# Two-layer block: mLSTM, gated delta rule, MLPs, layer norms

A Trainium2 kernel in Tile, and a series of changes to it. Each change is traced through the code, then its result is given.

The residual stream sits in SBUF as eight 128-row tiles of 544 columns, 512 prompt tokens and eight samples of four tokens. `load_w` brings in a weight block by DMA and splits it into a high and a low part, and `mm3` accumulates three products of these parts on the Tensor engine in a PSUM tile. The second layer projects units, passes each through `conv`, and runs `prepare`, `invert`, `scan`, `decode` and `update` as generators that lanes advance one step at a time between the projection matmuls. PSUM is divided into tags `g`, `a`, `s` and `t` with 3, 2, 2 and 1 banks. Tile slots and the tracked reads and writes of each tile order the engines.

## The inputs

The reference program's inputs, by name, type and shape:

~~~text
x_prompt: float32 [1, 512, 1024]
x_sample: float32 [8, 4, 1024]
state_mlstm_C: float32 [1, 8, 8, 64, 128]
state_mlstm_n: float32 [1, 8, 8, 64]
state_mlstm_m: float32 [1, 8, 8]
state_gdn_S: float32 [1, 8, 16, 128, 128]
state_gdn_conv: float32 [1, 8, 3, 4096]
a_w_in: float32 [1, 1024, 3088]
a_gate_b: float32 [1, 16]
a_norm_w: float32 [1, 1024]
a_w_out: float32 [1, 1024, 1024]
b_w_in: float32 [1, 1024, 6176]
b_conv_w: float32 [1, 4, 4096]
b_dt_bias: float32 [1, 16]
b_a_log: float32 [1, 16]
b_norm_w: float32 [1, 2048]
b_w_out: float32 [1, 2048, 1024]
mlp_w1: float32 [2, 1024, 4096]
mlp_w2: float32 [2, 4096, 1024]
ln1_g: float32 [2, 1024]
ln1_b: float32 [2, 1024]
ln2_g: float32 [2, 1024]
ln2_b: float32 [2, 1024]
~~~

## The kernel

This version passes the check below. Parts that the changes do not touch are left out, as marked.

~~~python
import math
from contextlib import ExitStack
import concourse.bass as bass
import concourse.tile as tile
from concourse import mybir
from concourse._compat import with_exitstack
from concourse.masks import make_identity
F32 = mybir.dt.float32
F32R = mybir.dt.float32r
BF16 = mybir.dt.bfloat16
AF = mybir.ActivationFunctionType
ALU = mybir.AluOpType
PSUM = bass.MemoryType.PSUM
P = 128
D = 1024
KD = D // P
TP = 512
NB = 8
TS = 4
NS = NB * TS
N = TP + NS
HN = N // 2
NCH = TP // P
HA = 8
HV = 16
FF = 4096
ALPHA = (2.0 * 2) ** 0.25
GATE_CAP = 15.0
LN_EPS = 1e-5
RMS_EPS = 1e-6
NEG = -1e30
CLAMP = -40.0
HP = 400
AHEAD = 300
BANKS = (3, 2, 2, 1)
NST = 2
NOT = 6
NU = 1
NA = 4
NX = 2
NCV = 4
NKQ = 3
NVT = 3
WBUFS = (2, 2, 2)
SPE = (0, 1)
XD = (0, 0)
WEX = (1, 2)
NK = 4
LATE = (0, -1)
ONCE = "aggtagssgggass"
WL = (1, 1)
HNX = (9, 3, 4, 2, 5, 6, 7)
HORD = (8, 9, 10, 11, 15, 14, 13, 12, 7, 6, 5, 4, 3, 2, 1, 0)
ORDER_A = "p0 s0 p1 s1 d0 y0 p2 s2 p3 s3 w0 d1 y1 w1"
ORDER = "p0 p1 p2 p3 y0 w0 p4 p5 y1 w1 p6 p7 y2 w2 y3 w3"
PERIODS = {"p0": (3, 3, 4), "y0": (5, 5, 6), "p7": (3, 3, 6)}
C_GB = 0
C_ANW = 1
C_BNW = C_ANW + 8
C_LN = C_BNW + 16
C_CW = C_LN + 64
C_DT = C_CW + 128
C_AL = C_DT + 1
C_N = C_AL + 1
# ... lines 65 to 90 left out
):
    nc = tc.nc
    V, S, G, T = nc.vector, nc.scalar, nc.gpsimd, nc.tensor
    dma = nc.sync.dma_start
    cp = ctx.enter_context(tc.tile_pool(name="cp", bufs=1))
    wp = ctx.enter_context(tc.tile_pool(name="wp", bufs=2))
    pg = ctx.enter_context(tc.tile_pool(name="pg", bufs=4, space=PSUM))
    pm = ctx.enter_context(tc.tile_pool(name="pm", bufs=2, space=PSUM))
    def r32(ap):
        return ap.bitcast(F32)
    def split(hi, lo, src):
        S.copy(hi, src)
        V.tensor_tensor(lo, src, r32(hi), op=ALU.subtract)
    def mtile(tag="a"):
        return pm.tile([P, 512], F32, tag=tag, name="pm_" + tag, bufs=BANKS["gast".index(tag)])
    wide, once = [], []
    def gtile():
        tag = "g"
        if once:
            tag = once.pop(0)
        elif wide:
            wide.append(wide.pop(0))
            tag = wide[-1]
        if tag != "g":
            return mtile(tag)[:, :HN]
        return pg.tile([P, 512], F32, tag="g", name="pg_t", bufs=BANKS[0])[:, :HN]
    HS = (slice(0, HN), slice(HN, N))
    XR = [cp.tile([P, N], F32, name=f"XR{j}") for j in range(KD)]
    XH = [cp.tile([P, N], F32R, name=f"XH{j}") for j in range(KD)]
    XL = [cp.tile([P, N], F32R, name=f"XL{j}") for j in range(KD)]
    wn, wx = [0], [None]
    class Lane:
        def __init__(self):
            self.period, self.left, self.work = 1, 1, []
        def add(self, key, steps):
            self.work.append((key, steps))
        def step(self):
            key, steps = self.work[0]
            if next(steps, self) is self:
                self.work.pop(0)
                done.add(key)
        def tick(self):
            self.left -= 1
            if self.left <= 0 and self.work:
                self.left = self.period
                self.step()
    lanes, done = [], set()
    def tick():
        for lane in lanes:
            lane.tick()
    def finish(*keys):
        while not done.issuperset(keys):
            for lane in lanes:
                if lane.work:
                    lane.step()
    def load_w(src, alloc=None):
        wn[0] += 1
        pool = wx[0] if wx[0] is not None and wn[0] % 2 else wp
        raw = pool.tile([P, KD, P], F32, tag="wraw", name="wraw", bufs=WBUFS[0])
        if alloc is None:
            wh = wp.tile([P, KD, P], F32R, tag="wh", name="wh", bufs=WBUFS[1])
            wl = wp.tile([P, KD, P], F32R, tag="wl", name="wl", bufs=WBUFS[2])
        else:
            wh, wl = alloc()
        with tc.high_priority(offset=AHEAD if lanes else 0):
            dma(raw, src)
            split(wh, wl, raw)
        return wh, wl
    def mm3(ps, h, wh, wl, xh, xl, first=True, last=True):
        n = len(xh)
        for k in range(n):
            for q, (wt, xt) in enumerate(((wh, xh), (wh, xl), (wl, xh))):
                T.matmul(
                    ps,
                    lhsT=wt[:, k, :],
                    rhs=xt[k][:, HS[h]],
                    start=first and k == 0 and q == 0,
                    stop=last and k == n - 1 and q == 2,
                )
            tick()
    def gate_w(i, wt=None):
        raw = wp.tile([P, KD, P], F32, tag="wraw", name="wraw", bufs=WBUFS[0])
        raw = raw.rearrange("p k m -> p (k m)")[:, 0:KD * 48].rearrange("p (k m) -> p k m", k=KD)
        dma(raw, wg[i])
        if wt is None:
            wt = wp.tile([P, KD, P], F32R, tag="wh", name="wh", bufs=WBUFS[1])
        V.memset(r32(wt[:, :, 48:64]), 0.0)
        split(wt[:, :, 0:48], wt[:, :, 64:112], raw)
        return wt
    def gate_mm(ps, wt, h, k):
        for q in (0, 1) if k == 0 else (1, 0):
            xt, m = ((XH, 112), (XL, 48))[q]
            T.matmul(ps[0:m], lhsT=wt[:, k, 0:m], rhs=xt[k][:, HS[h]], start=k == 0 and q == 0, stop=k == KD - 1 and q == 0)
    def projs(srcs, alloc=None, skip=2):
        ws = [load_w(src, alloc if i >= skip else None) for i, src in enumerate(srcs)]
        pss = [[None, None] for _ in srcs]
        for h in range(2):
            for i, (wh, wl) in enumerate(ws):
                pss[i][h] = gtile()
                mm3(pss[i][h], h, wh, wl, XH, XL)
        return pss
    def proj(src, alloc=None):
        return projs([src], alloc, 0)[0]
    wga, w0 = gate_w(0), load_w(wa[0])
    for j in range(KD):
        dma(XR[j], xT[:, j, :])
        split(XH[j], XL[j], XR[j])
    cst = cp.tile([P, C_N], F32, name="cst")
    dma(cst, consts)
    ident = cp.tile([P, P], F32, name="ident")
    make_identity(nc, ident)
    identb = cp.tile([P, P], BF16, name="identb")
    V.tensor_copy(identb, ident)
    hmr = cp.tile([P, 2, HV], F32R, name="hmr")
    hm = r32(hmr)
    onesr = cp.tile([P, P], F32R, name="onesr")
    ones = r32(onesr)
    def cval(v, name):
        t = cp.tile([P, 1], F32, name=name)
        V.memset(t, v)
        return t
# ... lines 212 to 214 left out
    maskw = cp.tile([P, 2, P], BF16, name="maskw")
    masks = cp.tile([P, 2, P], BF16, name="masks")
    bmask = cp.tile([P, NB], F32, name="bmask")
    dmask = cp.tile([P, HV], F32, name="dmask")
    blk = cp.tile([P, 4], F32, name="blk")
    par = cp.tile([P, 3], F32, name="par")
    bm16 = cp.tile([P, 8], F32, name="bm16")
    lvl = {i: cp.tile([P, P], BF16, name=f"lvl{i}") for i in (0, 1)}
    with tc.tile_pool(name="tmpc", bufs=1) as tp:
        z = tp.tile([P, 512], F32, name="z0")
        V.memset(z, 0.0)
        f1 = tp.tile([P, P], F32, name="f1")
        f2 = tp.tile([P, P], F32, name="f2")
# ... lines 228 to 231 left out
        b4 = tp.tile([P, P], F32, name="b4")
# ... lines 233 to 236 left out
        o1 = tp.tile([P, P], F32, name="o1")
        V.memset(o1, 1.0)
        S.copy(onesr, o1)
        rowm = tp.tile([P, 32], F32, name="rowm")
        G.affine_select(rowm, o1[:, :32], pattern=[[-4, 32]], compare_op=ALU.is_ge, fill=0.0, base=0, channel_multiplier=1)
        G.affine_select(rowm, rowm, pattern=[[4, 32]], compare_op=ALU.is_ge, fill=0.0, base=3, channel_multiplier=-1)
        V.tensor_tensor(bmask, rowm[:, 0:8], rowm[:, 8:16], op=ALU.add)
        V.tensor_tensor(bmask, bmask, rowm[:, 16:24], op=ALU.add)
        V.tensor_tensor(bmask, bmask, rowm[:, 24:32], op=ALU.add)
# ... lines 246 to 257 left out
        prev = tp.tile([P, P], F32, name="bd0")
        V.tensor_copy(prev, ident)
        for i in lvl:
            w = 2 << i
            cur = tp.tile([P, P], F32, name=f"bd{i + 1}")
# ... lines 263 to 266 left out
    class LayerNorm:
        def __init__(self, idx, last=False):
            self.idx, self.last, self.c = idx, last, [None, None]
        def place(self, bpool, big, spool, small):
            self.bpool, self.big, self.spool, self.small = bpool, big, spool, small
            return self
        def tmp(self):
            return self.spool.tile([P, HN], F32, tag=self.small[0], name="lnt", bufs=self.small[1])
        def shift(self, j, h):
            x = XR[j][:, HS[h]]
            if j == 0:
                ps = gtile()
                T.matmul(ps, lhsT=ones, rhs=x, start=True, stop=True)
                self.c[h] = self.tmp()
                S.mul(self.c[h], ps, 1.0 / P)
            V.tensor_tensor(x, x, self.c[h], op=ALU.subtract)
        def feed(self, j, h):
            x = XR[j][:, HS[h]]
            if j == 0:
                self.b = self.bpool.tile([P, 3, HN], F32, tag=self.big[0], name="lnb", bufs=self.big[1])
# ... lines 287 to 328 left out
    def add_res(j, h, ps, first):
        x = XR[j][:, HS[h]]
        V.scalar_tensor_tensor(x, x, ALPHA if first else 1.0, ps, op0=ALU.mult, op1=ALU.add)
    def out_proj(src, yh, yl, first, ln=None):
        for jj in range(4):
            wh, wl = load_w(src[jj])
            for u in range(2):
                for h in range(2):
                    ps = gtile()
                    mm3(ps, h, wh[:, 4 * u:4 * u + 4, :], wl[:, 4 * u:4 * u + 4, :], yh, yl)
                    add_res(2 * jj + u, h, ps, first)
                    if ln:
                        ln.shift(2 * jj + u, h)
    def out_proj_ln(src, yh, yl, ln, alloc, nxt=None):
        ws = [load_w(src[jj], alloc if jj in WEX else None) for jj in range(4)]
        start = nxt() if nxt else None
        def part(ps, h, j, k0, k1):
            wh, wl = ws[j // 2]
            u = 4 * (j % 2)
            mm3(ps, h, wh[:, u + k0:u + k1, :], wl[:, u + k0:u + k1, :], yh[k0:k1], yl[k0:k1], k0 == 0, k1 == 4)
# ... lines 349 to 366 left out
    def mlp(layer, ln, nxt=None):
        with ExitStack() as hx:
            hp, hw, hr = (hx.enter_context(tc.tile_pool(name=f"{nm}{layer}", bufs=1, reuse_waits="tile"))
# ... lines 370 to 372 left out
            def extra():
                return tuple(hw.tile([P, KD, P], F32R, tag="wx", name="wx", bufs=4) for _ in range(2))
            for f in range(2):
                hid = {m: hp.tile([P, 2, N], F32R, tag=f"h{m}", name=f"h{m}") for m in HORD}
# ... lines 377 to 379 left out
                for m in range(16):
                    pss = first[m] if m < len(first) else proj(w1[layer, f * 16 + m])
                    a = hr.tile([P, N], F32, tag="relu", name="relu", bufs=2)
# ... lines 383 to 396 left out
                else:
# ... lines 398 to 410 left out
                    out_proj_ln(w2c[layer], hh[12:16], hl[12:16], ln, extra,
                                nxt and (lambda: nxt(lambda: hp.tile([P, KD, P], F32R, tag=f"h{spare.pop(0)}", name="wn"))))
            wx[0] = None
            wide.clear()
    def softplus(tile, out, x, r):
        u, w, l, e = (tile("sp_" + nm)[r, :] for nm in "uwle")
        S.activation(u, x, AF.Abs)
        S.activation(u, u, AF.Exp, scale=-1.0)
        V.tensor_scalar(w, u, 1.0, None, op0=ALU.add)
        S.activation(l, w, AF.Ln)
        S.activation(e, l, AF.Exp, scale=-1.0)
        V.scalar_tensor_tensor(w, w, -1.0, u, op0=ALU.add, op1=ALU.subtract)
        V.tensor_tensor(w, w, e, op=ALU.mult)
        V.tensor_tensor(l, l, w, op=ALU.subtract)
        V.scalar_tensor_tensor(out, x, 0.0, l, op0=ALU.max, op1=ALU.add)
    def sigmoid_chain(t, src):
        if src is not None:
            V.tensor_scalar(t, src, CLAMP, None, op0=ALU.max)
        S.activation(t, t, AF.Exp, scale=-1.0)
        S.activation(t, t, AF.Ln, bias=1.0)
        S.activation(t, t, AF.Exp, scale=-1.0)
    def rstd(out, in_, scale):
        S.activation(out, in_, AF.Ln, bias=eps_rms, scale=scale)
        S.activation(out, out, AF.Exp, scale=-0.5)
    def selector(pool, g, n):
        t = pool.tile([P, 4, n], F32R, tag=f"sel{n}", name=f"sel{n}")
        V.tensor_copy(t, hm[:, 0, 4 * g:4 * g + 4].unsqueeze(2).to_broadcast([P, 4, n]))
        return t
    def expand_rows(pool, src, g):
        t = pool.tile([P, 4, NS], F32, tag="ots", name="exprow")
        V.tensor_tensor(
            t,
            src.unsqueeze(1).to_broadcast([P, 4, NS]),
            dmask[:, 4 * g:4 * g + 4].unsqueeze(2).to_broadcast([P, 4, NS]),
            op=ALU.mult,
        )
        return t
    def expand_rows_r(pool, src, g, n):
        t = pool.tile([P, n, 4, NS], F32R, tag="onx", name="exprow_r")
        for q in range(n):
            V.tensor_tensor(
                t[:, q],
                r32(src)[:, TP:].unsqueeze(1).to_broadcast([P, 4, NS]),
                hm[:, q, 4 * g:4 * g + 4].unsqueeze(2).to_broadcast([P, 4, NS]),
                op=ALU.mult,
            )
        return t
    ln = LayerNorm(0)
    with tc.tile_pool(name="mc", bufs=1, reuse_waits="tile") as mc, ExitStack() as mx:
        R8 = slice(0, 8)
        RF = slice(32, 40)
        RR = [mc.tile([P, N], F32R, name=f"RRa{q}") for q in range(2)]
        css = mc.tile([P, NS], F32, name="cssa")
        colp = mc.tile([P, NCH, 72], F32, name="colpa")
        ntile = mc.tile([P, 4, 129], F32, name="cnp")
        for t in RR:
            G.memset(r32(t), 0.0)
        with tc.tile_pool(name="mg", bufs=1, reuse_waits="tile") as mg:
            def gt(nm, tag=None):
                return mg.tile([P, N], F32, tag=tag or "mg_" + nm, name="mg_" + nm)
            cs, mall = gt("cs"), gt("mall")
            mprev = mg.tile([P, 4 + NB], F32, name="mprev")
# ... lines 473 to 478 left out
            gb15 = mg.tile([P, 1], F32, name="gb15")
# ... lines 480 to 499 left out
            m0t = mg.tile([P, NB], F32, name="m0t")
# ... lines 501 to 506 left out
            t8 = mg.tile([P, NB], F32, name="t8")
# ... lines 508 to 517 left out
            def segs(t):
                return (
                    t[R8, :TP].rearrange("p (c t) -> p c t", t=P),
                    t[R8, TP:].rearrange("p (b t) -> p b t", t=TS),
                )
# ... lines 523 to 535 left out
            mo = mg.tile([P, 1 + NB], F32, name="mo")
# ... lines 537 to 544 left out
        mb = mx.enter_context(tc.tile_pool(name="mb", bufs=1, reuse_waits="tile"))
        ml = mx.enter_context(tc.tile_pool(name="ml", bufs=1, reuse_waits="tile"))
        ma = mx.enter_context(tc.tile_pool(name="ma", bufs=1, reuse_waits="tile"))
        ln.place(mb, ("KX", 2), ml, ("WB", 3))
        E2 = (slice(0, 64), slice(64, 128))
        kwz = [ma.tile([P, 3 * P], F32, name=f"kwz{q}") for q in range(2)]
        qz_ = [ma.tile([P, 2, N], F32, name=f"qz{q}") for q in range(2)]
        QX = ma.tile([P, 2, (NB + 1) * P], F32, name="QX")
        KQX = [ma.tile([P, 2, 2, P], F32, name=f"KQX{q}") for q in range(2)]
# ... lines 554 to 556 left out
        def project(u):
# ... lines 558 to 560 left out
            kf = ma.tile([P, N], F32, tag="kf", name="kf", bufs=2)
            qz = qz_[u % 2]
            WB = ml.tile([P, N], F32, tag="WB", name="WB", bufs=3)
            vtok = ml.tile([P, NCH, 2, 129], F32, tag="vtok", name="vtok", bufs=2)
            G.memset(vtok[:, :, :, 128:129], 1.0)
            Em = ml.tile([P, 2, NCH, P], F32, tag="Em", name="Em", bufs=2)
            if i == 0:
                vsx_[0] = ma.tile([P, 4, NS], F32, tag="vsx", name="vsx", bufs=2)
# ... lines 569 to 576 left out
            for j in range(2):
                pss = proj(wa[base + 2 + j])
                vf = ml.tile([P, N], F32, tag="vf", name="vf", bufs=2)
# ... lines 580 to 598 left out
            qsx = ma.tile([P, 2, NS], F32, tag="qsx", name="qsx", bufs=4)
# ... lines 600 to 606 left out
        def head_out(pn, n, em):
            d = ma.tile([P, 2], F32, tag="ho_d", name="ho_d", bufs=2)[:, :n]
            ss = ma.tile([P, 2], F32, tag="ho_ss", name="ho_ss", bufs=2)[:, :n]
            t = ma.tile([P, 2], F32, tag="ho_t", name="ho_t", bufs=2)[:, :n]
            S.activation(d, pn[:, :, 128], AF.Abs)
            for q in range(n):
                sq = ma.tile([P, P], BF16, tag="ho_sq", name="ho_sq", bufs=2)
# ... lines 614 to 620 left out
            hn = ma.tile([P, 2, P], F32, tag="ho_hn", name="ho_hn", bufs=2)[:, :n]
            V.tensor_tensor(hn, pn[:, :, 0:P], d.unsqueeze(2).to_broadcast([P, n, P]), op=ALU.mult)
            return hn
        def scan(st):
            u, kf, qz, WB, vtok, Em = (st[x] for x in ("u", "kf", "qz", "WB", "vtok", "Em"))
            oT = [mb.tile([P, N], F32, tag="oT", name="oTa", bufs=6) for _ in range(2)]
            CN = ntile[:, u]
            late = []
            def turn():
                cc, hn = late.pop(0)
                pt = mtile("s")
                for e in range(2):
                    T.transpose(pt[:, e * P:(e + 1) * P], hn[:, e], ident)
                for e in range(2):
                    S.copy(oT[e][:, cc], pt[:, e * P:(e + 1) * P])
            for ch in range(NCH):
# ... lines 637 to 644 left out
                sw = ma.tile([P, 2, P], F32, tag="sw", name="sw", bufs=2)
                V.tensor_tensor(sw, pk[:, P:3 * P].rearrange("p (e t) -> p e t", e=2), Em[:, :, ch], op=ALU.mult)
                if ch:
                    qs = ma.tile([P, 2, P], F32, tag="qs", name="qs", bufs=2)
# ... lines 649 to 668 left out
        def decode(g, ua, ub):
            cn = ma.tile([P, 2, NB, 129], F32, tag="cn", name="cn")
# ... lines 671 to 681 left out
            scol = ma.tile([P, 4], F32, tag="scol", name="scol")
# ... lines 683 to 687 left out
            Es = ma.tile([P, P], F32, tag="Es", name="Es")
# ... lines 689 to 692 left out
            sw = ma.tile([P, P], F32, tag="sws", name="sws")
# ... lines 694 to 698 left out
            vr = ma.tile([P, 129], F32, tag="vr", name="vr")
            V.tensor_copy(vr[:, 0:P], pt[:, 0:P])
            V.memset(vr[:, P:P + 1], 1.0)
            wkm = ma.tile([P, NB], F32, tag="wkm", name="wkm")
            V.tensor_scalar(wkm, bmask, scol[:, 2:3], None, op0=ALU.mult)
            KX = [mb.tile([P, NB, P], F32, tag="KX", name="KX", bufs=2) for _ in range(2)]
# ... lines 705 to 722 left out
            for i in range(2):
                WB = (ua, ub)[i]["WB"]
# ... lines 725 to 732 left out
        def gate_out(g, oTs):
            yv = [mb.tile([P, 2, N], F32R, tag="yv", name="yva", bufs=4) for _ in range(4)]
            yh, yl = [t[:, 0] for t in yv], [t[:, 1] for t in yv]
            for h in range(4):
                pss = proj(wa[12 * g + 8 + h])
                sgm = ml.tile([P, N], F32, tag="vf", name="sgma", bufs=2)
                for q in range(2):
                    V.tensor_scalar(sgm[:, HS[q]], pss[q], CLAMP, None, op0=ALU.max)
                sigmoid_chain(sgm, None)
                V.scalar_tensor_tensor(sgm, sgm, cst[:, C_ANW + 4 * g + h:C_ANW + 4 * g + h + 1], oTs[h],
                                       op0=ALU.mult, op1=ALU.mult)
                split(yh[h], yl[h], sgm)
            units[2 * g]["y"] = yh, yl
        def out(g, yh, yl):
            if g == 0:
                out_proj(wao[g], yh, yl, True, ln)
            else:
                if WL[0]:
                    wide[:] = "agsgasg"
                out_proj_ln(wao[g], yh, yl, ln,
                            lambda: (ml.tile([P, KD, P], F32R, tag="Em", name="wx", bufs=2),
                                     ml.tile([P, KD, P], F32R, tag="vtok", name="wx", bufs=2)))
# ... lines 755 to 775 left out
        def products():
            pss, first = [], [[] for _ in ws]
            once.extend(ONCE)
            for h in range(2):
                pss.append(gtile())
                for k in range(KD):
                    gate_mm(pss[h], wg_, h, k)
                for i, w in enumerate(ws):
                    first[i].append(gtile())
                    mm3(first[i][h], h, *w, XH, XL)
            nxt_b.extend((pss, first))
# ... lines 787 to 789 left out
    with tc.tile_pool(name="gc", bufs=1, reuse_waits="tile") as gc, ExitStack() as gx:
        RB = slice(0, 16)
        RA = slice(32, 48)
        RR = gc.tile([P, N], F32R, name="RRb")
        RE = gc.tile([P, NCH + NB], F32R, name="RE")
        colp = gc.tile([P, NCH, 4 * HV], F32, name="colpb")
        ecol = gc.tile([P, NCH, HV], F32, name="ecol")
        css = gc.tile([P, NS], F32, name="css")
        for t in (RR, RE):
            V.memset(r32(t), 0.0)
        gb, gl, gp = (gx.enter_context(tc.tile_pool(name=nm, bufs=1, reuse_waits="tile")) for nm in ("gb", "gl", "gp"))
        def gt(nm):
            tag = "yh" if nm in ("cs", "sp", "sp_e", "gd") else "oT"
            return gb.tile([P, N], F32, tag=tag, name="gg_" + nm, bufs={"yh": 4, "oT": NOT}[tag])
# ... lines 804 to 806 left out
        sgn = gc.tile([P, 1], F32, name="sgn")
# ... lines 808 to 813 left out
        def gates():
            softplus(gt, sp[0:48], x[0:48], slice(0, 48))
            nega = gc.tile([P, 1], F32, name="nega")
# ... lines 817 to 825 left out
            eg = gc.tile([P, NCH + NB], F32, name="eg")
# ... lines 827 to 834 left out
            for sz, nseg, sl in ((P, NCH, slice(0, TP)), (TS, NB, slice(TP, N))):
                gs = Gc[RB, sl].rearrange("p (c t) -> p c t", t=sz)
                V.tensor_tensor(
                    rmask[RB, sl].rearrange("p (c t) -> p c t", t=sz),
                    gs[:, :, sz - 1:sz].to_broadcast([16, nseg, sz]), gs, op=ALU.subtract)
            S.activation(cs[96:112], rmask[RB], AF.Exp)
            for dst, o, t in ((RR, 0, r1), (RR, 64, Gc), (RE, 0, eg)):
# ... lines 842 to 850 left out
        gd = gx.enter_context(tc.tile_pool(name="gd", bufs=2, space=bass.MemoryType.DRAM))
        ln.place(gl, ("kq", NKQ), gl, ("cv", NCV))
        W = 3 + TP + 7 * NB
        WC = W - 3
        def samp(t):
            return t[:, 3 + TP:W].rearrange("p (b t) -> p b t", t=7)
        def tl(name, tag=None, bufs=1, n=4, dt=F32):
            return gp.tile([P, n, P], dt, tag=tag or name, name=name, bufs=bufs)
        def cv(name, n):
            return gl.tile([P, n], F32, tag="cv", name=name, bufs=NCV)
        def conv(ct, cvt, slot, dp, ds, pss):
            pre = cv("pre", W)
            G.memset(pre[:, 0:3], 0.0)
            G.tensor_copy(samp(pre)[:, :, 0:3], cvt[:, slot])
            S.copy(pre[:, 3:3 + HN], pss[0])
            S.copy(pre[:, 3 + HN:3 + TP], pss[1][:, :TP - HN])
            S.copy(samp(pre)[:, :, 3:7], pss[1][:, TP - HN:HN].rearrange("p (b t) -> p b t", t=TS))
            cvo = gp.tile([P, 27], F32, tag="cvo", name="cvo", bufs=2)
            G.tensor_copy(cvo[:, 0:3], pre[:, TP:TP + 3])
            G.tensor_copy(cvo[:, 3:27].rearrange("p (b t) -> p b t", t=3), samp(pre)[:, :, 4:7])
            dma(o_conv[:, ct, :], cvo)
            accw = cv("acc", W)
            acc = accw[:, 0:WC]
            cw = [cst[:, C_CW + 4 * ct + q:C_CW + 4 * ct + q + 1] for q in range(4)]
            S.activation(acc, pre[:, 0:WC], AF.Copy, scale=cw[0])
            for q in range(1, 4):
                V.scalar_tensor_tensor(acc, pre[:, q:q + WC], cw[q], acc, op0=ALU.mult, op1=ALU.add)
            sgm = pre[:, 0:WC]
            sigmoid_chain(sgm, acc)
            dp = acc[:, 0:TP] if dp is None else dp
            V.tensor_tensor(dp, acc[:, 0:TP], sgm[:, 0:TP], op=ALU.mult)
            a3, s3 = (t[:, TP + 3:W].rearrange("p (b t) -> p b t", t=7)[:, :, 0:4] for t in (accw, pre))
            V.tensor_tensor(ds, a3, s3, op=ALU.mult)
            return dp, pre[:, 0:TP]
        def spare():
            return tuple(gp.tile([P, KD, P], F32R, tag=tag, name="wx", bufs=n) for tag, n in (("U", NU), ("X", NX)))
        def project(u):
            g, base, ct = u // 2, 12 * (u // 2) + 4 * (u % 2), 4 * u
            st = {"u": u}
            cvt = gp.tile([P, 4, NB, 3], F32, tag="cvt", name="cvt", bufs=2)
            dma(cvt, conv0[:, ct:ct + 4])
            kq = gl.tile([P, 2, TP], F32, tag="kq", name="kq", bufs=NKQ)
            nrm = gp.tile([P, 4, 2, NCH], F32, tag="nrm", name="nrm", bufs=3)
            lnk, lnq = nrm[:, 0, 0], nrm[:, 0, 1]
            ktok = tl("ktok", bufs=NKQ)
            vtok = gl.tile([P, 2, NCH, P], F32, tag="vtok", name="vtokb", bufs=NVT)
            if u % 2 == 0:
                rows["kqx"] = gp.tile([P, 2, 4, NS], F32, tag="kqx", name="kqx", bufs=2)
                rows["vsx"] = gp.tile([P, 4, NS], F32, tag="vsx", name="vsxb", bufs=2)
            kqx, vsx = rows["kqx"], rows["vsx"]
            j0 = 2 * (u % 2)
            for w in range(2):
                pss = first.pop(0) if first else proj(wb[base + w])
                xs = kqx[:, w, j0].rearrange("p (b t) -> p b t", t=TS)
                dst, sq = conv(ct + w, cvt, w, kq[:, w], xs, pss)
                G.tensor_copy(kqx[:, w, j0 + 1], kqx[:, w, j0])
                pt = mtile("t")
                if w == 0:
# ... lines 909 to 911 left out
                    for ch in range(NCH):
                        sq = gp.tile([P, P], BF16, tag="k_sq", name="k_sq", bufs=1)
# ... lines 914 to 920 left out
            cols2 = lambda o: colp[:, :, HV * o + 2 * u:HV * o + 2 * u + 2]
            wide = lambda t: t.unsqueeze(2).to_broadcast([P, NCH, 2])
            scl = gp.tile([P, 3, NCH, 2], F32, tag="scl", name="scl", bufs=3)
            S.activation(nrm[:, 1, 0], lnk, AF.Exp, scale=0.5)
# ... lines 925 to 929 left out
            for j in range(2):
                pss = first.pop(0) if first else proj(wb[base + 2 + j], spare if u == 0 else None)
                vf, _ = conv(ct + 2 + j, cvt, 2 + j, None, vsx[:, j0 + j].rearrange("p (b t) -> p b t", t=TS), pss)
                pt = mtile("t")
                for ch in range(NCH):
                    T.transpose(pt[:, ch * P:(ch + 1) * P], vf[:, ch * P:(ch + 1) * P], ident)
                V.tensor_tensor(
                    vtok[:, j], pt.rearrange("p (c d) -> p c d", c=NCH),
                    scl[:, 1, :, j:j + 1].to_broadcast([P, NCH, P]), op=ALU.mult)
            st.update(nrm=nrm, scl=scl, kq=kq, ktok=ktok, vtok=vtok, kqx=kqx, vsx=vsx)
            return st
        def prepare(st):
            u, kq = st["u"], st["kq"]
            sel = lambda q, j: hmr[:, q, 2 * u + j:2 * u + j + 1].to_broadcast([P, P])
            glc = gp.tile([P, 2, NCH + NB], F32, tag="glc", name="glc", bufs=6)
            pl = mtile()[:, 0:2 * (NCH + NB)].rearrange("p (j n) -> p j n", j=2)
            for j in range(2):
                T.matmul(pl[:, j], lhsT=sel(0, j), rhs=RE, start=True, stop=True)
            V.tensor_copy(glc, pl)
            yield
            dg = gd.tile([8, 4, 1056], F32, tag="dg", name="dg")
            dx = gd.tile([8, 8, 16, 16], F32, tag="dx", name="dx")
            U, As = tl("U", n=8, bufs=NU), []
            room = V.memset(U[:, 0, 0:1], 0.0)
            for cp2 in range(2):
                cols = slice(cp2 * 256, cp2 * 256 + 256)
                pk = mtile()
                for q in range(2):
                    c0 = (2 * cp2 + q) * P
                    with tc.issue_after(room.ins):
                        T.matmul(pk[:, q * 256:(q + 1) * 256], lhsT=kq[:, 0, c0:c0 + P], rhs=kq[:, :, c0:c0 + P],
                                 start=True, stop=True)
                pkv = pk.rearrange("p (c r t) -> p c r t", c=2, r=2)
                A = tl("A", bufs=NA)
                for j in range(2):
                    pe = mtile()
                    T.matmul(pe, lhsT=identb, rhs=maskw.unsqueeze(2).to_broadcast([P, 2, 2, P]), start=True, stop=False,
                             skip_group_check=True)
                    for q in range(2):
# ... lines 969 to 971 left out
                    for q in range(2):
                        ch = 2 * cp2 + q
                        S.activation(Eh[:, 2 * q:2 * q + 2], pe.rearrange("p (r c t) -> p r c t", r=2, c=2)[:, :, q], AF.Exp,
                                     bias=st["scl"][:, 0, ch, j:j + 1])
                    Ev = Eh.rearrange("p (c r) t -> p c r t", c=2)
                    V.tensor_tensor(U[:, 4 * cp2 + 2 * j:4 * cp2 + 2 * j + 2], pkv[:, :, 0], Ev[:, :, 0], op=ALU.mult)
                    V.tensor_tensor(A[:, 2 * j:2 * j + 2], pkv[:, :, 1], Ev[:, :, 1], op=ALU.mult)
                    yield
                for b32 in range(4):
                    R = slice(b32 * 32, b32 * 32 + 32)
                    dma(dg[4 * cp2:4 * cp2 + 4, b32, 0:1024].rearrange("s (r c) -> r s c", c=32), U[R, 4 * cp2:4 * cp2 + 4, R])
                As.append(A)
            ub = gp.tile([64, 16, 16], F32, tag="ub", name="ub", bufs=1)
            dgv = dg.rearrange("s b x -> (s b x)").rearrange("(q y) -> q y", y=528)[:, 0:512]
            dma(ub, dgv.rearrange("q (i c) -> q i c", c=32)[:, :, 0:16])
            xb = gp.tile([64, 16, 16], F32, tag="xb", name="xb", bufs=1)
            tb = gp.tile([64, 64], F32, tag="tb", name="tb", bufs=1)
            V.memset(xb, 0.0)
            V.memset(xb.rearrange("p a b -> p (a b)")[:, 0:256:17], 1.0)
            for r in range(15, 0, -1):
                n = 16 - r
                tv = tb[:, 0:r * n].rearrange("p (a b) -> p a b", b=n)
                V.tensor_tensor(tv, ub[:, 0:r, r:r + 1].to_broadcast([64, r, n]),
                                xb[:, r:r + 1, r:16].to_broadcast([64, r, n]), op=ALU.mult)
                V.tensor_tensor(xb[:, 0:r, r:16], xb[:, 0:r, r:16], tv, op=ALU.subtract)
                if r % 3 == 0:
                    yield
            dma(dx.rearrange("s b i j -> (s b) (i j)"), xb.rearrange("p i j -> p (i j)"))
            xc = gp.tile([P, 8, 16], F32, tag="ub", name="xc", bufs=1)
            dma(xc, dx.rearrange("s b i j -> (b i) s j"))
            st.update(U=U, A=As, glc=glc, xc=xc)
        DB, DT, Z, ZX = (gp.tile([P, 8, n], F32, name=nm) for nm, n in (("DB", 32), ("DT", 32), ("Z", 32), ("ZX", 64)))
        G.memset(Z, 0.0)
        G.memset(ZX, 0.0)
        Q = [slice(32 * q, 32 * q + 32) for q in range(4)]
        LO, HI = slice(0, 64), slice(64, P)
        def invert(st):
            U, xc = st["U"], st["xc"]
            X = tl("X", n=8, bufs=NX)
            G.memset(X, 0.0)
            for q in range(2):
                G.tensor_scalar(DB[:, :, 16 * q:16 * q + 16], xc, par[:, q:q + 1], None, op0=ALU.mult)
            def bank(n):
                return mtile()[:, 0:8 * n].rearrange("p (s x) -> p s x", s=8)
            def transposed():
                V.transpose(DT.rearrange("p s x -> p (s x)"), DB.rearrange("p s x -> p (s x)"))
# ... lines 1018 to 1038 left out
            Z32 = gp.tile([P, 8, 32], F32, tag="Z32", name="Z32")
# ... lines 1040 to 1048 left out
            for s in range(8):
# ... lines 1050 to 1052 left out
                R = Q[1]
# ... lines 1054 to 1071 left out
        def q_scales(sa, sb, lnq):
            S.activation(sa, lnq, AF.Exp, bias=ln_pk, scale=-1.0)
            V.tensor_scalar(sb, lnq, -0.5, -0.5 * math.log(P), op0=ALU.mult, op1=ALU.add)
        def norm_heads(po, n, sa, sb, tag="go_on"):
            ss = gp.tile([P, 2], F32, tag="go_ss", name="go_ss", bufs=2)[:, :n]
            for q in range(n):
                sq = gp.tile([P, P], BF16, tag="go_sq", name="go_sq", bufs=2)
                S.activation(sq, po[:, q], AF.Square, accum_out=ss[:, q:q + 1])
            S.activation(ss, ss, AF.Ln, bias=eps_rms, scale=sa)
            S.activation(ss, ss, AF.Exp, bias=sb, scale=-0.5)
            on = tl(tag, n=2, bufs=2 if tag == "go_on" else 1)[:, :n]
            V.tensor_tensor(on, po, ss.unsqueeze(2).to_broadcast([P, n, P]), op=ALU.mult)
            return on
        def scan(st):
            u, kq, ktok, vtok, glc, nrm, scl = (st[x] for x in ("u", "kq", "ktok", "vtok", "glc", "nrm", "scl"))
            oT = [gb.tile([P, TP], F32, tag="oT", name="oT", bufs=NOT) for _ in range(2)]
            St = tl("St", n=2, bufs=2)
            late = []
            def turn():
                cc, on = late.pop(0)
                pt = mtile("s")
                for j in range(2):
                    T.transpose(pt[:, j * P:(j + 1) * P], on[:, j], ident)
                for j in range(2):
                    S.copy(oT[j][:, cc], pt[:, j * P:(j + 1) * P])
            for ch in range(NCH):
                cc = slice(ch * P, (ch + 1) * P)
                X, A = st["X"], st["A"][ch // 2]
# ... lines 1100 to 1139 left out
        def state(g, h, q):
            t = gp.tile([P, 4, P], F32, tag="sst", name="sst", bufs=2 * NST)
            dma(t, s0[g, :, h, 4 * q:4 * q + 4])
            return t
        def states(g, order):
            ahead = []
            for hq in order:
                ahead.append(state(g, *hq))
                if len(ahead) > 2:
                    yield ahead.pop(0)
            yield from ahead
        def decode(g, ua, ub):
# ... lines 1152 to 1156 left out
            scol = gp.tile([P, 4], F32, tag="scol", name="scolb")
# ... lines 1158 to 1164 left out
            nrm = gp.tile([P, 6], F32, tag="nrms", name="nrms")
# ... lines 1166 to 1170 left out
            ecs = gp.tile([P, 1], F32, tag="ecs", name="ecs")
# ... lines 1172 to 1181 left out
            yield
            pk = mtile("s")[:, :256]
            T.matmul(pk, lhsT=kqf[:, 0], rhs=kqf, start=True, stop=True)
            UA = tl("UAs", n=2)
            V.tensor_tensor(UA, pk.rearrange("p (r t) -> p r t", r=2), Es, op=ALU.mult)
            sx = tl("sx")
            C, X, XT, Z = (sx[:, q] for q in range(4))
# ... lines 1189 to 1214 left out
            pt = mtile("s")
            for q, src in enumerate((vsx.rearrange("p h t -> p (h t)"), kqs[:, 0], kqs[:, 1], kqf[:, 0])):
                T.transpose(pt[:, q * P:(q + 1) * P], src, ident)
            tok = tl("tok")
            S.copy(tok[:, 0:3], pt[:, 0:3 * P].rearrange("p (q d) -> p q d", q=3))
            khl = tl("khl", n=2, dt=F32R)
            split(khl[:, 0], khl[:, 1], pt[:, 3 * P:])
            V.tensor_scalar(tok[:, 0], tok[:, 0], scol[:, 1:2], None, op0=ALU.mult)
            V.scalar_tensor_tensor(tok[:, 0], tok[:, 1], scol[:, 2:3], tok[:, 0], op0=ALU.mult, op1=ALU.add)
# ... lines 1224 to 1227 left out
            S.copy(v0, pv)
            vhl = tl("vhl", "Es", n=2, dt=F32R)
            S.activation(vhl[:, 0], pv, AF.Copy, scale=scol[:, 3:4])
            V.scalar_tensor_tensor(vhl[:, 1], pv, scol[:, 3:4], r32(vhl[:, 0]), op0=ALU.mult, op1=ALU.subtract)
            yield
            po = mtile("s")[:, :P]
# ... lines 1234 to 1240 left out
            osm = gp.tile([P, P], F32, tag="osm", name="osm", bufs=2)
            S.copy(osm, pt)
            ua["osm"] = osm
            ua["dec"] = khl, vhl
        def update(g, ua, ub):
            khl, vhl = (r32(t) for t in ua["dec"])
            sts = states(g, [(h, q) for q in range(2) for h in range(4)])
            for q in range(2):
                VM = []
                for w in range(2):
                    VM.append(tl("VM", ("tok", "sx")[w], dt=F32R))
                    for r in range(4):
                        G.tensor_scalar(VM[w][:, r], vhl[:, w], bmask[:, 4 * q + r:4 * q + r + 1], None, op0=ALU.mult)
                for h in range(4):
                    st = next(sts)
                    glc = (ua if h < 2 else ub)["glc"][:, h % 2]
                    for r in range(4):
                        bb = NCH + 4 * q + r
                        G.tensor_scalar(st[:, r], st[:, r], glc[:, bb:bb + 1], None, op0=ALU.mult)
                    if h == 0:
                        yield
                    KM = tl("KM", ("kqs", "UAs")[h % 2], n=2, dt=F32R)
                    S.activation(KM, khl, AF.Copy, scale=blk[:, h:h + 1])
                    pS = mtile("s").rearrange("p (b d) -> p b d", b=4)
                    for i, (a, b) in enumerate(((0, 0), (0, 1), (1, 0))):
                        T.matmul(pS, lhsT=KM[:, a], rhs=VM[b], start=(i == 0), stop=(i == 2))
                    V.tensor_tensor(st, st, pS, op=ALU.add)
                    dma(o_ss[g, :, h, 4 * q:4 * q + 4], st)
                    yield
        def gate_out(g):
            yh, yl = [], []
            for h in range(4):
                pss = proj(wb[12 * g + 8 + h])
                sgm = cv("sgmz", N)
                for q in range(2):
                    V.tensor_scalar(sgm[:, HS[q]], pss[q], CLAMP, None, op0=ALU.max)
                sigmoid_chain(sgm, None)
                for q in range(2):
                    V.scalar_tensor_tensor(
                        sgm[:, HS[q]], pss[q], cst[:, C_BNW + 4 * g + h:C_BNW + 4 * g + h + 1], sgm[:, HS[q]],
                        op0=ALU.mult, op1=ALU.mult)
                ua, ub = units[2 * g:2 * g + 2]
                finish(f"s{2 * g + h // 2}", f"d{g}")
                V.tensor_tensor(sgm[:, :TP], sgm[:, :TP], (ua if h < 2 else ub)["oT"][h % 2], op=ALU.mult)
                V.tensor_tensor(sgm[:, TP:], sgm[:, TP:], ua["osm"][:, h * NS:(h + 1) * NS], op=ALU.mult)
                yh.append(gb.tile([P, N], F32R, tag="yh", name="gyh", bufs=4))
                yl.append(gb.tile([P, N], F32R, tag="oT", name="gyl", bufs=NOT))
                split(yh[h], yl[h], sgm)
            units[2 * g]["y"] = yh, yl
        def out(g, yh, yl):
            spare = [("vtok", NVT)] * 3 + [("kq", NKQ)]
            if g < 3:
                out_proj(wbo[g], yh, yl, g == 0, ln if g == 2 else None)
            else:
                if WL[1]:
                    wide[:] = "agsgasg"
                out_proj_ln(wbo[g], yh, yl, ln,
                            lambda: tuple(gl.tile([P, KD, P], F32R, tag=spare[0][0], name="wx", bufs=spare.pop(0)[1]) for _ in range(2)))
        rows, units = {}, []
        def unit(u):
            yield from prepare(units[u])
            yield from invert(units[u])
        def after(keys, steps):
            while not done.issuperset(keys):
                yield
            yield from steps
        lane_i, lane_s, lane_d = lanes[:] = [Lane() for _ in range(3)]
        for w in ORDER.split():
            what, i = w[0], int(w[1])
            for lane, period in zip(lanes, PERIODS.get(w, ())):
                lane.period = period
            if what == "p":
# ... lines 1313 to 1323 left out
            else:
                out(i, *units[2 * i]["y"])
                done.add(f"w{i}")
        lanes.clear()
    ln = LayerNorm(3, last=True)
    mlp(1, ln)
_INS = ["xT", "consts", "cn0", "m0", "s0", "conv0", "wg", "wa", "wao", "wb", "wbo", "w1", "w2a", "w2b", "w2c"]
_OUTS = [
# ... lines 1332 to 1343 left out
    def tiles(w):
        k, m = w.shape
        return w.reshape(k // P, P, m // P, P).transpose(2, 1, 0, 3)
    def cols(v):
        return np.ascontiguousarray(v.reshape(-1, P).T)
    def padded(parts, rows):
        t = np.zeros((P,) + parts[0].shape[1:], f32)
        for a, r in zip(parts, rows):
            t[r:r + a.shape[0]] = a
        return t
# ... lines 1354 to 1364 left out
    def outw(w):
        g = w.shape[0] // 512
        t = w.reshape(g, 4, P, 4, 2, P)
        return t.transpose(0, 3, 2, 4, 1, 5).reshape(g, 4, P, KD, P)
# ... lines 1369 to 1435 left out
def kernel(**inputs):
# ... lines 1437 to 1442 left out
    for name in _INS:
        a = packed[name]
        arrays[f"in_{name}"] = a
        args.append(nc.dram_tensor(f"in_{name}", a.shape, mybir.dt.from_np(a.dtype), kind="ExternalInput").ap())
    for name, shape in _OUTS:
        args.append(nc.dram_tensor(f"out_{name}", shape, F32, kind="ExternalOutput").ap())
# ... lines 1449 to 1453 left out
~~~

## The check

Each version is built for the chip and then run in the instruction-level simulator with its race detector on. The run must end, and the outputs must be finite and agree with the reference within bounds. A version can fail by a data race (a PSUM bank conflict among them), a semaphore race, a deadlock, NaN or inf, wrong values, a read of memory that it has not written, or a refusal by the build. The simulator fills memory that was never written with NaN and refuses most reads of bytes that still belong to an earlier tile. Tile gives a tile its slot at its first write; tiles of one tag take their slots in the order in which the code first writes them, while other ready work may be reordered; a deadlock over slots is found when the kernel is built.

## Change 1, to the kernel above

~~~diff
--- before.py
+++ after.py
@@ -147,14 +147,13 @@
         wn[0] += 1
         pool = wx[0] if wx[0] is not None and wn[0] % 2 else wp
         raw = pool.tile([P, KD, P], F32, tag="wraw", name="wraw", bufs=WBUFS[0])
+        dma(raw, src)
         if alloc is None:
             wh = wp.tile([P, KD, P], F32R, tag="wh", name="wh", bufs=WBUFS[1])
             wl = wp.tile([P, KD, P], F32R, tag="wl", name="wl", bufs=WBUFS[2])
         else:
             wh, wl = alloc()
-        with tc.high_priority(offset=AHEAD if lanes else 0):
-            dma(raw, src)
-            split(wh, wl, raw)
+        split(wh, wl, raw)
         return wh, wl
     def mm3(ps, h, wh, wl, xh, xl, first=True, last=True):
         n = len(xh)
@@ -860,17 +859,16 @@
             return gl.tile([P, n], F32, tag="cv", name=name, bufs=NCV)
         def conv(ct, cvt, slot, dp, ds, pss):
             pre = cv("pre", W)
-            G.memset(pre[:, 0:3], 0.0)
-            G.tensor_copy(samp(pre)[:, :, 0:3], cvt[:, slot])
+            V.memset(pre[:, 0:3], 0.0)
+            V.tensor_copy(samp(pre)[:, :, 0:3], cvt[:, slot])
             S.copy(pre[:, 3:3 + HN], pss[0])
             S.copy(pre[:, 3 + HN:3 + TP], pss[1][:, :TP - HN])
             S.copy(samp(pre)[:, :, 3:7], pss[1][:, TP - HN:HN].rearrange("p (b t) -> p b t", t=TS))
             cvo = gp.tile([P, 27], F32, tag="cvo", name="cvo", bufs=2)
-            G.tensor_copy(cvo[:, 0:3], pre[:, TP:TP + 3])
-            G.tensor_copy(cvo[:, 3:27].rearrange("p (b t) -> p b t", t=3), samp(pre)[:, :, 4:7])
+            V.tensor_copy(cvo[:, 0:3], pre[:, TP:TP + 3])
+            V.tensor_copy(cvo[:, 3:27].rearrange("p (b t) -> p b t", t=3), samp(pre)[:, :, 4:7])
             dma(o_conv[:, ct, :], cvo)
-            accw = cv("acc", W)
-            acc = accw[:, 0:WC]
+            acc = cv("acc", WC)
             cw = [cst[:, C_CW + 4 * ct + q:C_CW + 4 * ct + q + 1] for q in range(4)]
             S.activation(acc, pre[:, 0:WC], AF.Copy, scale=cw[0])
             for q in range(1, 4):
@@ -879,8 +877,13 @@
             sigmoid_chain(sgm, acc)
             dp = acc[:, 0:TP] if dp is None else dp
             V.tensor_tensor(dp, acc[:, 0:TP], sgm[:, 0:TP], op=ALU.mult)
-            a3, s3 = (t[:, TP + 3:W].rearrange("p (b t) -> p b t", t=7)[:, :, 0:4] for t in (accw, pre))
-            V.tensor_tensor(ds, a3, s3, op=ALU.mult)
+            a3, s3 = acc[:, TP + 3:WC], sgm[:, TP + 3:WC]
+            V.tensor_tensor(
+                ds[:, 0:7],
+                a3[:, 0:49].rearrange("p (b t) -> p b t", t=7)[:, :, 0:4],
+                s3[:, 0:49].rearrange("p (b t) -> p b t", t=7)[:, :, 0:4],
+                op=ALU.mult)
+            V.tensor_tensor(ds[:, 7], a3[:, 49:53], s3[:, 49:53], op=ALU.mult)
             return dp, pre[:, 0:TP]
         def spare():
             return tuple(gp.tile([P, KD, P], F32R, tag=tag, name="wx", bufs=n) for tag, n in (("U", NU), ("X", NX)))
@@ -903,7 +906,7 @@
                 pss = first.pop(0) if first else proj(wb[base + w])
                 xs = kqx[:, w, j0].rearrange("p (b t) -> p b t", t=TS)
                 dst, sq = conv(ct + w, cvt, w, kq[:, w], xs, pss)
-                G.tensor_copy(kqx[:, w, j0 + 1], kqx[:, w, j0])
+                V.tensor_copy(kqx[:, w, j0 + 1], kqx[:, w, j0])
                 pt = mtile("t")
                 if w == 0:
                     for ch in range(NCH):
@@ -1249,22 +1252,20 @@
                 VM = []
                 for w in range(2):
                     VM.append(tl("VM", ("tok", "sx")[w], dt=F32R))
-                    for r in range(4):
-                        G.tensor_scalar(VM[w][:, r], vhl[:, w], bmask[:, 4 * q + r:4 * q + r + 1], None, op0=ALU.mult)
+                    V.tensor_tensor(VM[w], vhl[:, w:w + 1].to_broadcast([P, 4, P]),
+                                    bmask[:, 4 * q:4 * q + 4].unsqueeze(2).to_broadcast([P, 4, P]), op=ALU.mult)
                 for h in range(4):
                     st = next(sts)
-                    glc = (ua if h < 2 else ub)["glc"][:, h % 2]
-                    for r in range(4):
-                        bb = NCH + 4 * q + r
-                        G.tensor_scalar(st[:, r], st[:, r], glc[:, bb:bb + 1], None, op0=ALU.mult)
-                    if h == 0:
-                        yield
                     KM = tl("KM", ("kqs", "UAs")[h % 2], n=2, dt=F32R)
                     S.activation(KM, khl, AF.Copy, scale=blk[:, h:h + 1])
                     pS = mtile("s").rearrange("p (b d) -> p b d", b=4)
                     for i, (a, b) in enumerate(((0, 0), (0, 1), (1, 0))):
                         T.matmul(pS, lhsT=KM[:, a], rhs=VM[b], start=(i == 0), stop=(i == 2))
-                    V.tensor_tensor(st, st, pS, op=ALU.add)
+                    glc = (ua if h < 2 else ub)["glc"][:, h % 2]
+                    for r in range(4):
+                        bb = 4 * q + r
+                        t = st[:, r]
+                        V.scalar_tensor_tensor(t, t, glc[:, NCH + bb:NCH + bb + 1], pS[:, r], op0=ALU.mult, op1=ALU.add)
                     dma(o_ss[g, :, h, 4 * q:4 * q + 4], st)
                     yield
         def gate_out(g):
~~~

The change drops the priority block in `load_w`, moves the Pool copies around `conv` to the Vector engine, narrows `acc` to `WC` columns with a split sample product, and in `update` builds `VM` by broadcast and fuses state scaling into the add. Two things are to be checked: whether `a3` and `s3` select the columns selected before, and whether every slot `load_w` and `update` wait for can be released.

`W` is 3 + 512 + 56 = 571 and `WC` is 568. The old views began at column 515 and took the first four of every seven columns, so sample b used 515 + 7b to 518 + 7b and the last used 564 to 567. Now `a3` and `s3` are columns 515 to 567. `a3[:, 0:49]` holds seven samples at the same starts and `a3[:, 49:53]` is 564 to 567, so the selection is equal, and all 568 columns are written.

In `load_w`, `alloc()` only names tiles. The first writes stay `raw`, `wh`, `wl`, so each tag keeps its order; the dropped priority only moved ready work.

In `update`, each `VM` tile of `q = 1` needs the slot of the one from `q = 0`, whose matmuls are emitted earlier. `next(sts)` for state k loads no state past k + 2, and state k + 2 takes the slot, one of four of tag `sst`, of state k - 2, whose store is emitted earlier. `pS` gets three matmuls and four Vector reads with no `yield` between, so every access of its `s` bank is emitted in one step; the dropped `yield` stood before `pS` was written.

Verdict: it passes the check.

Result: the version passed the check.

## Change 2, to the kernel above

~~~diff
--- before.py
+++ after.py
@@ -866,11 +866,10 @@
             S.copy(pre[:, 3 + HN:3 + TP], pss[1][:, :TP - HN])
             S.copy(samp(pre)[:, :, 3:7], pss[1][:, TP - HN:HN].rearrange("p (b t) -> p b t", t=TS))
             cvo = gp.tile([P, 27], F32, tag="cvo", name="cvo", bufs=2)
-            G.tensor_copy(cvo[:, 0:3], pre[:, TP:TP + 3])
-            G.tensor_copy(cvo[:, 3:27].rearrange("p (b t) -> p b t", t=3), samp(pre)[:, :, 4:7])
+            V.tensor_copy(cvo[:, 0:3], pre[:, TP:TP + 3])
+            V.tensor_copy(cvo[:, 3:27].rearrange("p (b t) -> p b t", t=3), samp(pre)[:, :, 4:7])
             dma(o_conv[:, ct, :], cvo)
-            accw = cv("acc", W)
-            acc = accw[:, 0:WC]
+            acc = cv("acc", WC)
             cw = [cst[:, C_CW + 4 * ct + q:C_CW + 4 * ct + q + 1] for q in range(4)]
             S.activation(acc, pre[:, 0:WC], AF.Copy, scale=cw[0])
             for q in range(1, 4):
@@ -879,8 +878,13 @@
             sigmoid_chain(sgm, acc)
             dp = acc[:, 0:TP] if dp is None else dp
             V.tensor_tensor(dp, acc[:, 0:TP], sgm[:, 0:TP], op=ALU.mult)
-            a3, s3 = (t[:, TP + 3:W].rearrange("p (b t) -> p b t", t=7)[:, :, 0:4] for t in (accw, pre))
-            V.tensor_tensor(ds, a3, s3, op=ALU.mult)
+            a3, s3 = acc[:, TP + 3:WC], sgm[:, TP + 3:WC]
+            V.tensor_tensor(
+                ds[:, 0:7],
+                a3[:, 0:49].rearrange("p (b t) -> p b t", t=7)[:, :, 0:4],
+                s3[:, 0:49].rearrange("p (b t) -> p b t", t=7)[:, :, 0:4],
+                op=ALU.mult)
+            V.tensor_tensor(ds[:, 7], a3[:, 49:53], s3[:, 49:53], op=ALU.mult)
             return dp, pre[:, 0:TP]
         def spare():
             return tuple(gp.tile([P, KD, P], F32R, tag=tag, name="wx", bufs=n) for tag, n in (("U", NU), ("X", NX)))
~~~

The change moves the two `cvo` copies in `conv` to the Vector engine, allocates `acc` with `WC` columns, and writes `ds` as seven samples plus one. Two things are to be checked: whether the slices of `a3` and `s3` stay inside written columns and match all eight samples, and whether the `cvo` copies read `pre` before `sigmoid_chain` overwrites it through `sgm`.

`WC` is 568, and the taps write `acc` over all of 0 to 567, reading `pre[:, q:q + WC]` up to column 570. `pre` is filled there: 0 to 2 by the memset, 3 to 514 by the two copies from `pss`, and 515 to 570 by the sample copies of three and four columns. `a3` and `s3` start at 515 and are 53 wide. Seven groups of seven give samples at 515 + 7b, and `a3[:, 49:53]` is 564 to 567, where sample 7 starts (515 + 49). `ds[:, 0:7]` and `ds[:, 7]` together take 28 + 4 = 32 columns, so all eight samples match and no unwritten column is read.

The `cvo` copies read `pre` at 512 to 514 and at the last three columns of each sample. The first write into `sgm`, which is `pre[:, 0:WC]`, is the `V.tensor_scalar` at the head of `sigmoid_chain`, emitted later. Both touch the same tile, so the write waits for the tracked reads, and `cvo` holds the values before the activation.

Verdict: it passes the check.

Result: the version passed the check.

## Change 3, on top of change 2

~~~diff
--- before.py
+++ after.py
@@ -866,10 +866,11 @@
             S.copy(pre[:, 3 + HN:3 + TP], pss[1][:, :TP - HN])
             S.copy(samp(pre)[:, :, 3:7], pss[1][:, TP - HN:HN].rearrange("p (b t) -> p b t", t=TS))
             cvo = gp.tile([P, 27], F32, tag="cvo", name="cvo", bufs=2)
-            V.tensor_copy(cvo[:, 0:3], pre[:, TP:TP + 3])
-            V.tensor_copy(cvo[:, 3:27].rearrange("p (b t) -> p b t", t=3), samp(pre)[:, :, 4:7])
+            G.tensor_copy(cvo[:, 0:3], pre[:, TP:TP + 3])
+            G.tensor_copy(cvo[:, 3:27].rearrange("p (b t) -> p b t", t=3), samp(pre)[:, :, 4:7])
             dma(o_conv[:, ct, :], cvo)
-            acc = cv("acc", WC)
+            accw = cv("acc", W)
+            acc = accw[:, 0:WC]
             cw = [cst[:, C_CW + 4 * ct + q:C_CW + 4 * ct + q + 1] for q in range(4)]
             S.activation(acc, pre[:, 0:WC], AF.Copy, scale=cw[0])
             for q in range(1, 4):
@@ -907,7 +908,7 @@
                 pss = first.pop(0) if first else proj(wb[base + w])
                 xs = kqx[:, w, j0].rearrange("p (b t) -> p b t", t=TS)
                 dst, sq = conv(ct + w, cvt, w, kq[:, w], xs, pss)
-                G.tensor_copy(kqx[:, w, j0 + 1], kqx[:, w, j0])
+                V.tensor_copy(kqx[:, w, j0 + 1], kqx[:, w, j0])
                 pt = mtile("t")
                 if w == 0:
                     for ch in range(NCH):
~~~

The change returns the `cvo` copies to Pool, allocates `accw` with `W` columns and takes `acc` as its first `WC`, and moves the duplicate copy within `kqx` to the Vector engine. Two things are to be checked: whether that copy reads `kqx[:, w, j0]` only after both products into `ds` are written, and whether every column of `accw` that is read has been written.

`ds` is `xs`, a view of `kqx[:, w, j0]`. `conv` writes it with two Vector products, `ds[:, 0:7]` for 28 columns and `ds[:, 7]` for 4, which is all of `NS = 32`. Both are emitted before `conv` returns, and the copy into `kqx[:, w, j0 + 1]` comes next. The Trainium skill's page "VectorE: DVE Perf Modes" states that the drain after a Vector instruction does not make a same-engine read-after-write safe. Here the accesses are tracked on the tile `kqx`, so the copy waits on the completion of both products, although all three run on one engine.

`accw` has 571 columns and `acc` is its first 568. The `S.activation` tap and the three multiply-adds write all of 0 to 567. The taps and `sigmoid_chain` read within columns 0 to 567, the product into `dp` and the transposes of `vf` read columns 0 to 511, and `a3` lies in columns 515 to 567. Columns 568 to 570 are neither written nor read. The Pool `cvo` copies read `pre`, an SBUF tile, and the later write through `sgm` waits for these tracked reads.

Verdict: it passes the check.

Result: the version passed the check.
